# A change to a kernel

A Trainium2 kernel in Tile. Each change is traced through the code before it is run; then its result is given, and at the end why.

## The inputs

From the reference program:

~~~python
D_MODEL = 1024
BATCH = 1
SEQ = 256
DEPTH = 2
N_MIXERS = 2
ATTN_HEADS = 16
ATTN_HEAD_DIM = D_MODEL // ATTN_HEADS
ROT_DIM = ATTN_HEAD_DIM // 4
ROPE_THETA = 500000.0
MOBA_BLOCK = 256
MOBA_TOPK = 3
Q_CHUNK = 64
MLSTM_HEADS = 8
MLSTM_QK_DIM = D_MODEL // (2 * MLSTM_HEADS)
MLSTM_V_DIM = D_MODEL // MLSTM_HEADS
MLSTM_CHUNK = 64
GATE_SOFTCAP = 15.0
MLSTM_IN_WIDTH = 2 * MLSTM_HEADS * MLSTM_QK_DIM + MLSTM_HEADS * MLSTM_V_DIM + D_MODEL + 2 * MLSTM_HEADS
D_FF = ((8 * D_MODEL + 3 * 256 - 1) // (3 * 256)) * 256
RMS_EPS = 1e-6
kernel_name = "hybrid_moba_mlstm_swiglu"
_drawn_inputs = setup_inputs
def setup_inputs(seed: int = 0) -> dict:
    key = jax.random.key(seed)
    ks = jax.random.split(key, 16)
    n_attn = (DEPTH + 1) // 2
    n_mlstm = DEPTH // 2
    out_scale = (2 * DEPTH) ** -0.5
    def dense(k, shape, fan_in, scale=1.0):
        return jax.random.normal(k, shape, jnp.float32) * (scale * fan_in ** -0.5)
    def gain(k, shape):
        return 1.0 + 0.02 * jax.random.normal(k, shape, jnp.float32)
    x = jax.random.normal(ks[0], (BATCH, SEQ, D_MODEL), jnp.float32)
    attn_norm = gain(ks[1], (n_attn, D_MODEL))
    attn_w_qkv = dense(ks[2], (n_attn, D_MODEL, 3 * D_MODEL), D_MODEL)
    attn_w_o = dense(ks[3], (n_attn, D_MODEL, D_MODEL), D_MODEL, out_scale)
    mlstm_norm = gain(ks[4], (n_mlstm, D_MODEL))
    mlstm_w_in = dense(ks[5], (n_mlstm, D_MODEL, MLSTM_IN_WIDTH), D_MODEL)
    i_bias = 0.1 * jax.random.normal(ks[6], (n_mlstm, MLSTM_HEADS), jnp.float32)
    f_bias = (jnp.linspace(3.0, 6.0, MLSTM_HEADS, dtype=jnp.float32)[None, :]
              + 0.1 * jax.random.normal(ks[7], (n_mlstm, MLSTM_HEADS), jnp.float32))
    mlstm_b_gates = jnp.concatenate([i_bias, f_bias], axis=-1)
    mlstm_head_norm = gain(ks[8], (n_mlstm, D_MODEL))
    mlstm_w_out = dense(ks[9], (n_mlstm, D_MODEL, D_MODEL), D_MODEL, out_scale)
    ffn_norm = gain(ks[10], (DEPTH, D_MODEL))
    ffn_w_gate_up = dense(ks[11], (DEPTH, D_MODEL, 2 * D_FF), D_MODEL)
    ffn_w_down = dense(ks[12], (DEPTH, D_FF, D_MODEL), D_FF, out_scale)
    final_norm = gain(ks[13], (D_MODEL,))
    return {"x": x, "attn_norm": attn_norm, "attn_w_qkv": attn_w_qkv, "attn_w_o": attn_w_o,
            "mlstm_norm": mlstm_norm, "mlstm_w_in": mlstm_w_in, "mlstm_b_gates": mlstm_b_gates,
            "mlstm_head_norm": mlstm_head_norm, "mlstm_w_out": mlstm_w_out,
            "ffn_norm": ffn_norm, "ffn_w_gate_up": ffn_w_gate_up, "ffn_w_down": ffn_w_down,
            "final_norm": final_norm}
def setup_inputs(seed=0):
    import zlib
    import numpy as np
    out = dict(_drawn_inputs(seed))
    spreads = {}
    factors = {'attn_norm': 8.0,
     'mlstm_norm': 4.339,
     'mlstm_head_norm': 8.0,
     'ffn_norm': 4.773,
     'final_norm': 2.739}
    for name, (base, spread) in spreads.items():
        noise = np.random.default_rng([zlib.crc32(name.encode()), seed]).standard_normal(out[name].shape)
        drawn = base * np.exp(spread * noise) if base else spread * noise
        out[name] = __import__('jax').numpy.asarray(drawn.astype(out[name].dtype))
    for name, factor in factors.items():
        out[name] = (out[name] * factor).astype(out[name].dtype)
    return out
~~~

## The kernel

This version passes the check below. Parts that the changes do not touch are left out, as marked.

~~~python
from contextlib import ExitStack
import concourse.bass as bass
import concourse.tile as tile
from concourse import mybir
from concourse._compat import with_exitstack
F32 = mybir.dt.float32
F32R = mybir.dt.float32r
BF16 = mybir.dt.bfloat16
AF = mybir.ActivationFunctionType
ALU = mybir.AluOpType
PSUM = bass.MemoryType.PSUM
P = 128
S = 256
NF = 8
# ... lines 15 to 23 stand in the diff
def unit_names():
# ... lines 25 to 31 stand in the diff
        for j in range(4, NJ):
            while nd <= j - LAG and j >= 6:
                n.append((f"d{l}", nd // 2, nd % 2))
# ... lines 35 to 43 stand in the diff
    nc = tc.nc
    names = unit_names()
    index = {n: i for i, n in enumerate(names)}
    const = ctx.enter_context(tc.tile_pool(name="const", bufs=1))
    raw_pool = ctx.enter_context(tc.tile_pool(name="raw", bufs=RAW))
    w_pool = ctx.enter_context(tc.tile_pool(name="wsplit", bufs=8))
    xp = ctx.enter_context(tc.tile_pool(name="xp", bufs=1))
    sm = ctx.enter_context(tc.tile_pool(name="small", bufs=2))
    ps_pool = ctx.enter_context(tc.tile_pool(name="ps", bufs=4, space=PSUM))
    acc_pool = ctx.enter_context(tc.tile_pool(name="acc", bufs=4, space=PSUM))
    ctx.enter_context(tc.manual_schedule(engines={mybir.EngineType.PE}))
    def ps_tile():
        return ps_pool.tile([P, 512], F32, name="ps", tag="ps")
    def acc_tile():
        return acc_pool.tile([P, 512], F32, name="acc", tag="acc")
    warm = const.tile([P, S], BF16, name="warm")
    nc.gpsimd.memset(warm, 0.0)
    wps = acc_tile()
    for _ in range(WARM):
        nc.tensor.matmul(wps[:, 0:S], lhsT=warm[:, 0:P], rhs=warm, start=True, stop=True)
    dummy = const.tile([P, 1], F32, name="dummy")
# ... lines 65 to 101 stand in the diff
        prefetch(c + 1 + look)
        return split[c]
    tcos = tab_t[:, C_COS:C_COS + S]
    tsin = tab_t[:, C_SIN:C_SIN + S]
    amask = tab_t[:, C_AMASK:C_AMASK + S]
    ident = tab_t[:, C_ID:C_ID + P]
    meancol = const.tile([P, 1], F32, name="meancol")
    nc.gpsimd.memset(meancol, 1.0 / 1024.0)
    mhalf = const.tile([P, 2], F32, name="mhalf")
    nc.gpsimd.memset(mhalf, -0.5)
    def mm(o, lhsT, rhs, start, stop):
        nc.tensor.matmul(o, lhsT=lhsT, rhs=rhs, start=start, stop=stop, skip_group_check=True)
    def mm3(o, a, b, start, stop):
        mm(o, a[0], b[0], start, False)
        mm(o, a[0], b[1], False, False)
        mm(o, a[1], b[0], False, stop)
    class Norm:
        def __init__(self, col):
            self.col = col
# ... lines 121 to 126 stand in the diff
            nc.vector.scalar_tensor_tensor(out=self.l[:, f], in0=X[:, f], scalar=wc,
                                           in1=self.h[:, f].bitcast(F32), op0=ALU.mult, op1=ALU.subtract)
        def square(self, f):
            if self.ssum is None:
                self.ssum = sm.tile([P, S], F32, name="ssum", tag="ssum", bufs=1)
                nc.gpsimd.tensor_mul(self.ssum, X[:, f], X[:, f])
            else:
                sq = sm.tile([P, S], F32, name="sq", tag="sq")
                nc.gpsimd.tensor_mul(sq, X[:, f], X[:, f])
                nc.gpsimd.tensor_add(self.ssum, self.ssum, sq)
        def mean(self):
            ms = acc_tile()
            for t in range(2):
                mm(ms[:, t:t + 1], self.ssum[:, t * P:(t + 1) * P], meancol, True, True)
            self.r = sm.tile([P, 2], F32, name="r", tag="r")
            nc.vector.tensor_scalar(self.r, ms[:, 0:2], EPS, None, op0=ALU.add)
            nc.gpsimd.tensor_tensor(out=self.r, in0=self.r, in1=mhalf, op=ALU.pow)
        def rows(self):
            pb = acc_tile()
            for t in range(2):
                nc.tensor.transpose(pb[:, t * P:(t + 1) * P], self.r[:, t:t + 1].to_broadcast([P, P]), ident)
            self.R = sm.tile([P, S], F32, name="R", tag="R")
            nc.scalar.copy(self.R, pb[:, 0:S])
        def R2(self):
            return self.R.unsqueeze(1).to_broadcast([P, 2, S])
        def x(self, f):
# ... lines 153 to 212 stand in the diff
    fin = {}
    def final_part(b):
        xs = X[:, 2 * b:2 * b + 2].rearrange("p f t -> p (f t)")
        if b in (0, 3):
            fin[b] = sm.tile([P, 512], F32, name="fss", tag=f"fss{b}", bufs=1)
            nc.scalar.activation(fin[b], xs, AF.Square)
        else:
            sq = sm.tile([P, 512], F32, name="fsq", tag="fsq", bufs=1)
            nc.scalar.activation(sq, xs, AF.Square)
# ... lines 222 to 224 left out
        ms = ps_tile()
# ... lines 226 to 233 left out
        pb = ps_tile()
        for t in range(2):
            nc.tensor.transpose(pb[:, t * P:(t + 1) * P], r[:, t:t + 1].to_broadcast([P, P]), ident)
        for f in range(NF):
            nc.vector.scalar_tensor_tensor(out=X[:, f], in0=X[:, f], scalar=vt[:, V_FINAL + f:V_FINAL + f + 1],
                                           in1=pb[:, 0:S], op0=ALU.mult, op1=ALU.mult)
            if f % 2:
# ... lines 241 to 254 stand in the diff
        nc.vector.tensor_sub(u[:, 512:1024], mv, u[:, 0:512].bitcast(F32))
        st = pool.tile([P, 2, 768], F32R, name="stk", tag="stk", bufs=bufs)
        for hh in range(2):
            r = slice(hh * 64, hh * 64 + 64)
            nc.sync.dma_start(out=st[0:64, hh].bitcast(F32), in_=u[r, 0:768].bitcast(F32))
            nc.sync.dma_start(out=st[64:128, hh, 0:512].bitcast(F32), in_=u[r, 512:1024].bitcast(F32))
            nc.sync.dma_start(out=st[64:128, hh, 512:768].bitcast(F32), in_=u[r, 0:256].bitcast(F32))
        return st
    def dots(o, T, a0, na, m0, nm):
        a = T[:, 256 + a0:256 + a0 + na]
        mm(o, a, T[:, m0:m0 + nm], True, False)
        mm(o, a, T[:, 512 + m0:512 + m0 + nm], False, True)
    with ExitStack() as actx:
        ap = actx.enter_context(tc.tile_pool(name="attn", bufs=3))
        ap1 = actx.enter_context(tc.tile_pool(name="attn1", bufs=1))
# ... lines 270 to 273 left out
        VT = ap1.tile([P, 2, 16, P], F32R, name="VT")
        swap = [8 + i if i < 8 else i - 8 if i < 16 else i for i in range(32)]
        st = {}
        def rotary(hp, bank):
            b3 = bank.rearrange("p (g t) -> p g t", g=2)
            qk = ap.tile([P, 512], F32, name="qk", tag="qk", bufs=2)
# ... lines 280 to 286 left out
        def v_evict(n0, banks):
            for t in range(2):
                src = banks[t].rearrange("p (h two d) -> p h two d", two=2, d=64)
                dst = VT[:, t, n0 * 8:n0 * 8 + 8].rearrange("p (h two) d -> p h two d", two=2)
                for o in range(2):
                    hs, ls = slice(o * 64, o * 64 + 64), slice(64 - o * 64, 128 - o * 64)
                    nc.scalar.activation(dst[:, :, o, hs], src[:, :, o], AF.Copy, scale=n.r[:, t:t + 1])
                    nc.vector.scalar_tensor_tensor(out=dst[:, :, o, ls], in0=src[:, :, o], scalar=n.r[:, t:t + 1],
# ... lines 295 to 342 stand in the diff
                nc.scalar.copy(o[r, :], po[q, hh * S:(hh + 1) * S])
                nc.vector.tensor_add(o[r, :], po[r, hh * S:(hh + 1) * S], o[r, :])
            oh = ap.tile([P, S], F32R, name="oh", tag="oh", bufs=2)
            ol = ap.tile([P, S], F32R, name="ol", tag="ol", bufs=2)
# ... lines 347 to 404 stand in the diff
            t = fp.tile([P, 512], F32, name="tgu", tag="tgu", bufs=2)
            nc.vector.tensor_mul(t.rearrange("p (g t) -> p g t", g=2), bank.rearrange("p (g t) -> p g t", g=2),
                                 n.R2())
            s = fp.tile([P, S], F32, name="sil", tag="sil", bufs=2)
            nc.scalar.activation(s, t[:, 0:S], AF.Silu)
            hd = fp.tile([P, S], F32, name="hd", tag="hd", bufs=2)
            nc.vector.tensor_mul(hd, s, t[:, S:512])
            hh = fp.tile([P, S], F32R, name="hh", tag="hh", bufs=7)
            hl = fp.tile([P, S], F32R, name="hl", tag="hl", bufs=7)
            nc.scalar.copy(hh, hd)
            nc.vector.tensor_sub(hl, hd, hh.bitcast(F32))
            hid[j] = (hh, hl)
        banks = first_block(f"gu{l}", n)
        for j in range(4):
            post(j, banks[j])
        acc = []
        def down(j):
            if not acc:
                acc.extend(acc_tile() for _ in range(4))
            out_tiles(acc, unit(f"d{l}", j // 2, j % 2), hid.pop(j), j == 0, False)
        nd = 0
        for j in range(4, NJ):
# ... lines 427 to 439 stand in the diff
        mp = mctx.enter_context(tc.tile_pool(name="ml", bufs=2))
        m1 = mctx.enter_context(tc.tile_pool(name="ml1", bufs=1))
        gw = m1.tile([P, NF, 16], F32, name="gw")
        nc.scalar.dma_start(out=gw, in_=wg)
        gwh = m1.tile([P, NF, 16], F32R, name="gwh")
        gwl = m1.tile([P, NF, 16], F32R, name="gwl")
# ... lines 446 to 458 stand in the diff
        nc.gpsimd.memset(VV[:, :, :, 128:129].bitcast(F32), 1.0)
        nc.gpsimd.memset(VV[:, :, :, 257:258].bitcast(F32), 0.0)
        og = m1.tile([P, 2, 1024], F32, name="og")
        banks = first_block("mqk", n)
        mst = {}
        for hp in range(4):
            qkt = m1.tile([P, 512], F32, name=f"mqk{hp}")
# ... lines 466 to 473 left out
        def v_evict2(i, banks):
            for t in range(2):
                src = banks[t].rearrange("p (h d) -> p h d", d=P)
                vh = VV[:, t, 4 * i:4 * i + 4, 0:P]
                vl = VV[:, t, 4 * i:4 * i + 4, 129:257]
                nc.scalar.activation(vh, src, AF.Copy, scale=n.r[:, t:t + 1])
                nc.vector.scalar_tensor_tensor(out=vl, in0=src, scalar=n.r[:, t:t + 1], in1=vh.bitcast(F32),
                                               op0=ALU.mult, op1=ALU.subtract)
        G = m1.tile([P, 2, 16], F32, name="G")
        logf = m1.tile([P, 2, 8], F32, name="logf")
# ... lines 484 to 490 stand in the diff
                nc.vector.scalar_tensor_tensor(out=G[:, t], in0=tp[:, t * 16:(t + 1) * 16], scalar=n.r[:, t:t + 1],
                                               in1=vt[:, V_BIAS:V_BIAS + 16], op0=ALU.mult, op1=ALU.add)
            nc.scalar.activation(G, G, AF.Tanh, scale=1.0 / 15.0)
            nc.vector.tensor_scalar(G, G, 15.0, None, op0=ALU.mult)
            gf = G[:, :, 8:16]
            e = m1.tile([P, 2, 8], F32, name="ge")
            nc.vector.scalar_tensor_tensor(out=e, in0=gf, scalar=-1.0, in1=gf, op0=ALU.mult, op1=ALU.max)
            nc.scalar.activation(e, e, AF.Exp, scale=-1.0)
# ... lines 499 to 506 left out
            nc.vector.tensor_scalar(p, z2, 2.0 / 17.0, None, op0=ALU.mult)
            for c in (15, 13, 11, 9, 7, 5, 3, 1):
                nc.vector.scalar_tensor_tensor(out=p, in0=p, scalar=2.0 / c, in1=z2 if c > 1 else z, op0=ALU.add,
                                               op1=ALU.mult)
            nc.vector.scalar_tensor_tensor(out=logf, in0=gf, scalar=0.0, in1=p, op0=ALU.min, op1=ALU.subtract)
        zrow = m1.tile([8, S], F32, name="zrow")
        nc.gpsimd.memset(zrow, 0.0)
# ... lines 514 to 525 stand in the diff
            rows = m1.tile([8, 512], F32, name="rows", tag="rows")
            nc.scalar.copy(rows, rp[0:8, :])
            nc.vector.tensor_tensor_scan(mrow, rows[:, 0:S], rows[:, S:512], 0.0, ALU.add, ALU.max)
            for t in range(2):
                sl = slice(t * P, (t + 1) * P)
                nc.vector.tensor_tensor_scan(frow[:, sl], rows[:, sl], zrow[:, sl], 0.0, ALU.add, ALU.add)
            nc.vector.tensor_sub(frow, frow, mrow)
            nc.scalar.copy(AR[0:8, P:384], frow)
            nc.scalar.copy(AR[0:8, 0:P], frow[:, P:S])
# ... lines 535 to 546 stand in the diff
            E = mp.tile([P, 384], F32, name="E", tag="E", bufs=2)
            for i, b in enumerate((1, 0, 2)):
                nc.scalar.activation(E[:, i * P:(i + 1) * P], ep[:, i * P:(i + 1) * P], AF.Exp,
# ... lines 550 to 555 stand in the diff
            dots(sp[:, 0:P], T, P, P, P, P)
            nc.vector.scalar_tensor_tensor(out=E, in0=sp[:, 0:384], scalar=0.125, in1=E, op0=ALU.mult, op1=ALU.mult)
            ph = mp.tile([P, 384], F32R, name="mph", tag="mph", bufs=3)
            pl = mp.tile([P, 384], F32R, name="mpl", tag="mpl", bufs=3)
            nc.scalar.copy(ph, E)
# ... lines 561 to 586 stand in the diff
            ym[h] = y
        yt = {}
        def heads_c(h):
            y = ym.pop(h)
# ... lines 591 to 598 stand in the diff
                                           op1=ALU.subtract)
            yt[h] = (yh, yl)
        def o_evict(i, banks):
            rh = sm.tile([P, 2], F32, name="rh", tag="rh")
            nc.vector.tensor_scalar(rh, n.r, 0.5, None, op0=ALU.mult)
            for t in range(2):
# ... lines 605 to 637 stand in the diff
    import numpy as np
    t = np.zeros((P, C_END), np.float32)
    pos = np.arange(S, dtype=np.float32)
    inv = np.float32(500000.0) ** (-np.arange(0, 16, 2, dtype=np.float32) / np.float32(16))
    ang = pos[:, None] * inv.astype(np.float32)[None, :]
    cos, sin = np.cos(ang).T, np.sin(ang).T
# ... lines 644 to 652 left out
    t[:, C_EMASK:C_EMASK + S] = np.tile(np.where(i <= j, 0.0, -30000.0), (1, 2))
# ... lines 654 to 659 left out
def _chunks(d):
# ... lines 661 to 663 left out
    def pair(a, ca, cb, h):
        u = np.stack([cols(a, ca, ca + P), cols(a, cb, cb + P)], axis=2)
        return u[:, 4 * h:4 * h + 4].reshape(P, 1024)
    def wide(a, c0, i, h):
        k = (i % 2) * 4 + h * 2
        return cols(a, c0 + (i // 2) * 512, c0 + (i // 2) * 512 + 512)[:, k:k + 2].reshape(P, 1024)
    def rows(a, i, h):
        return a[(2 * i + h) * P:(2 * i + h + 1) * P]
# ... lines 672 to 694 stand in the diff
    return np.stack(out)
def kernel(**inputs):
    import numpy as np
    import concourse.bacc as bacc
    from concourse.bass_utils import run_bass_kernel_spmd
    d = {k: np.asarray(v) for k, v in inputs.items()}
    def col(v):
        return v.reshape(8, P).T
# ... lines 703 to 723 left out
~~~

## The check

Each version is built for the chip and then run in the instruction-level simulator with its race detector on. The run must end, and the outputs must be finite and agree with the reference within bounds. A version can fail by a data race, a semaphore race, a deadlock, NaN or inf, wrong values, a read of memory that it has not written, or a refusal by the build. The simulator fills memory that was never written with NaN and refuses most reads of bytes that still belong to an earlier tile. Tile gives a tile its slot at its first write; tiles of one tag take their slots in the order in which the code first writes them, while other ready work may be reordered; a deadlock over slots is found when the kernel is built. The race detector takes semaphore waits and drains, with what follows from them, as order. Queue order serves between TensorE's matmuls and transposes, except in the row-tile case below; on another engine it does not order a compute instruction's write after an earlier compute instruction's read, whatever the distance. It also counts as data races, when nothing orders them, two engines on one PSUM bank and 32-partition quadrant, reads included; two matmuls from different row tiles of one tiling mode into one bank and quadrant; and two Pool instructions in which different Q7 cores both read or both write the same 16 partitions, the cores being counted from each operand's start partition. A wait on an engine's compute instruction covers its earlier compute instructions. Most reads of SBUF or PSUM bytes last written under another tensor's name are refused, padding included.

## Change 1, to the kernel above

~~~diff
--- before.py
+++ after.py
@@ -15,9 +15,9 @@
 NJ = 22
 EPS = 1e-6
 LOOK = 4
-RAW = 6
+RAW = 4
 LAG = 5
-WARM = 40
+WARM = 20
 C_COS, C_SIN, C_AMASK, C_ID = 0, 256, 512, 768
 C_EMASK, C_TRIU, C_TRIS, C_ID2, C_END = 896, 1152, 1280, 1408, 1416
 V_ATTN, V_FFN0, V_MLSTM, V_FFN1, V_FINAL, V_HEAD, V_BIAS, V_END = 0, 8, 16, 24, 32, 40, 48, 64
@@ -25,7 +25,7 @@
     def each(name, ids):
         return [(name, i, h) for i in ids for h in range(2)]
     def outer(name):
-        return [(name, i, h) for h in range(2) for i in range(4)]
+        return [(name + "*", k, 0) for k in range(NF)]
     def ffn(l):
         n = outer(f"gu{l}")
         nd = 0
@@ -35,9 +35,10 @@
                 nd += 1
             n += each(f"gu{l}", [j])
         return n + [(f"d{l}", i // 2, i % 2) for i in range(nd, NJ)]
-    n = each("aqk", range(4)) + each("av", range(2)) + each("aqk", range(4, 8)) + each("av", range(2, 4))
+    n = outer("aqk") + each("av", (0, 1)) + each("aqk", (4, 5, 6)) + each("av", (2, 3)) + each("aqk", (7,))
     n += each("ao", range(4)) + ffn(0)
-    n += outer("mqk") + each("mv", range(4)) + each("mo", range(4)) + each("mout", range(4)) + ffn(1)
+    n += outer("mqk") + each("mv", (0, 1)) + each("mo", (0, 1)) + each("mv", (2, 3)) + each("mo", (2, 3))
+    n += each("mout", range(4)) + ffn(1)
     return n
 @with_exitstack
 def trunk_kernel(ctx: ExitStack, tc: tile.TileContext, x, w, wg, vec, tab, out):
@@ -65,37 +66,33 @@
     nc.scalar.activation(dummy, warm[:, 0:1], AF.Exp)
     X = xp.tile([P, NF, S], F32, name="X")
     vt = const.tile([P, V_END], F32, name="vt")
-    tab_t = const.tile([P, C_EMASK], F32, name="tab_t")
+    tab_t = const.tile([P, C_END], F32, name="tab_t")
     raws = []
     split = {}
-    pieces = {0: 4, 1: 2}
     def load(upto):
         while len(raws) < min(upto, len(names)):
             c = len(raws)
             raw = raw_pool.tile([P, 1024], F32, name="raw", tag="raw")
-            step = 1024 // min(pieces.get(c, 1), 2)
-            for o in range(0, 1024, step):
-                nc.sync.dma_start(out=raw[:, o:o + step], in_=w[c][:, o:o + step])
-                if c < 2:
-                    f = (2 * c + o // step) * 2
-                    nc.sync.dma_start(out=X[:, f:f + 2], in_=x[:, f:f + 2])
+            o = 0
+            if c == 0:
+                nc.sync.dma_start(out=raw[:, 0:S], in_=w[c][:, 0:S])
+                o = S
+            if c < NF:
+                nc.sync.dma_start(out=X[:, c], in_=x[:, c])
+            nc.sync.dma_start(out=raw[:, o:], in_=w[c][:, o:])
+            if c == 3:
+                nc.sync.dma_start(out=tab_t, in_=tab)
             raws.append(raw)
     def prefetch(upto):
         for c in range(len(split), min(upto, len(names))):
-            load(c + RAW)
+            load(c + RAW - 1)
             wh = w_pool.tile([P, 1024], F32R, name="wh", tag="wh")
             wl = w_pool.tile([P, 1024], F32R, name="wl", tag="wl")
-            step = 1024 // pieces.get(c, 1)
-            for o in range(0, 1024, step):
-                sl = slice(o, o + step)
+            for sl in (slice(0, S), slice(S, 1024)) if c == 0 else (slice(0, 1024),):
                 nc.scalar.copy(wh[:, sl], raws[c][:, sl])
                 nc.vector.tensor_sub(wl[:, sl], raws[c][:, sl], wh[:, sl].bitcast(F32))
-                if c < 2:
-                    k = 2 * (c * 2 + o // 512)
-                    if o % 512 == 0:
-                        n0.feed(k)
-                    if (o + step) % 512 == 0:
-                        n0.feed(k + 1)
+                if c < NF and sl.start == 0:
+                    n0.feed(c)
             split[c] = (wh, wl)
     def unit(name, i, h, look=LOOK):
         c = index[(name, i, h)]
@@ -121,6 +118,7 @@
             self.h = xp.tile([P, NF, S], F32R, name="xh", tag="xh")
             self.l = xp.tile([P, NF, S], F32R, name="xl", tag="xl")
             self.ssum = None
+            self.order = ExitStack()
         def feed(self, f):
             wc = vt[:, self.col + f:self.col + f + 1]
             nc.scalar.activation(self.h[:, f], X[:, f], AF.Copy, scale=wc)
@@ -153,60 +151,88 @@
             return (self.h[:, f], self.l[:, f])
         def xt(self, f, t):
             return (self.h[:, f, t * P:(t + 1) * P], self.l[:, f, t * P:(t + 1) * P])
-    def pair_block(name, ids, banks, n, wk, look=LOOK):
-        us = {}
-        for k in wk:
-            for i, b in zip(ids, banks):
-                if (i, k // 4) not in us:
-                    us[i, k // 4] = unit(name, i, k // 4, look)
-                u = us[i, k // 4]
+    def pair_block(name, i, n, bank):
+        for k in range(NF):
+            if k % 4 == 0:
+                u = unit(name, i, k // 4)
+            for g in range(2):
+                o = (k % 4) * S + g * P
+                mm3(bank[:, g * S:(g + 1) * S], (u[0][:, o:o + P], u[1][:, o:o + P]), n.x(k),
+                    k == 0 and g == 0, k == NF - 1)
+            yield
+    def first_block(name, n):
+        banks = [ps_tile() for _ in range(4)]
+        for k in range(NF):
+            u = unit(name + "*", k, 0)
+            for i in range(4):
                 for g in range(2):
-                    o = (k % 4) * S + g * P
-                    mm3(b[:, g * S:(g + 1) * S], (u[0][:, o:o + P], u[1][:, o:o + P]), n.x(k),
+                    o = i * S + g * P
+                    mm3(banks[i][:, g * S:(g + 1) * S], (u[0][:, o:o + P], u[1][:, o:o + P]), n.x(k),
                         k == 0 and g == 0, k == NF - 1)
-    def first_block(name, n, nb=4, outer=True):
-        banks = [ps_tile() for _ in range(nb)]
-        if outer:
-            pair_block(name, range(nb), banks, n, range(7))
-            n.mean()
-            pair_block(name, range(nb), banks, n, range(7, 8))
-        else:
-            for i in range(nb):
-                pair_block(name, [i], [banks[i]], n, range(8))
-                if i == 1:
-                    n.mean()
-        n.rows()
+            if k == 0:
+                n.order.close()
+            if k == 5:
+                n.mean()
+            if k == 6:
+                n.rows()
         return banks
-    def tok_block(name, i0, n):
+    def tok_block(name, i0, n, evict):
         banks = [acc_tile() for _ in range(2)]
-        for hf in range(2):
-            for k in range(4):
-                if k % 2 == 0:
-                    u = unit(name, i0 + hf, k // 2)
-                for t in range(2):
-                    wh, wl = (a[:, (k % 2) * 512:(k % 2 + 1) * 512] for a in u)
-                    mm3(banks[t], n.xt(hf * 4 + k, t), (wh, wl), hf == 0 and k == 0, hf == 1 and k == 3)
-            yield banks
+        for k in range(NF):
+            if k % 2 == 0:
+                u = unit(name, i0 + k // 4, k // 2 % 2)
+            for t in range(2):
+                wh, wl = (a[:, (k % 2) * 512:(k % 2 + 1) * 512] for a in u)
+                mm3(banks[t], n.xt(k, t), (wh, wl), k == 0, k == NF - 1)
+                yield
+        evict(i0 // 2, banks)
+    class Stream:
+        def __init__(self, *gens):
+            self.gens = list(gens)
+        def fill(self, steps):
+            while steps > 0 and self.gens:
+                ready, gen = self.gens[0]
+                if not ready():
+                    return
+                if next(gen, self) is self:
+                    self.gens.pop(0)
+                else:
+                    steps -= 1
+    def always():
+        return True
     def out_tiles(acc, u, rhs, first, last, fs=range(NF)):
         for f in fs:
             o = f * P
             mm3(acc[f // 2][:, (f % 2) * S:(f % 2 + 1) * S], (u[0][:, o:o + P], u[1][:, o:o + P]), rhs,
                 first and f % 2 == 0, last)
+    def out_steps(acc, name, i, src):
+        for b in range(4):
+            if b == 0:
+                if i == 0:
+                    acc.extend(acc_tile() for _ in range(4))
+                u, rhs = unit(name, i // 2, i % 2), src.pop(i)
+            out_tiles(acc, u, rhs, i == 0, False, fs=(2 * b, 2 * b + 1))
+            yield
     def residual(acc, b):
         xs = X[:, 2 * b:2 * b + 2].rearrange("p f t -> p (f t)")
         nc.vector.tensor_add(xs, xs, acc[b])
     def finish(acc, steps, col):
         n = Norm(col) if col is not None else None
+        if n is not None:
+            n.order.enter_context(
+                tc.manual_schedule(engines={mybir.EngineType.DVE, mybir.EngineType.Activation}))
         for b in range(4):
             for i, (u, rhs) in enumerate(steps):
                 out_tiles(acc, u, rhs, False, i == len(steps) - 1, fs=(2 * b, 2 * b + 1))
             residual(acc, b)
             if n is None:
                 final_part(b)
-            else:
-                n.feed(2 * b)
-                n.feed(2 * b + 1)
+            elif b > 0:
+                n.feed(2 * b - 2)
+                n.feed(2 * b - 1)
         if n is not None:
+            n.feed(6)
+            n.feed(7)
             for f in range(NF):
                 n.square(f)
         return n
@@ -241,14 +267,10 @@
                 nc.sync.dma_start(out=out[:, f - 1:f + 1], in_=X[:, f - 1:f + 1])
     n = n0 = Norm(V_ATTN)
     nc.sync.dma_start(out=vt, in_=vec)
-    load(2)
-    nc.sync.dma_start(out=tab_t, in_=tab[:, 0:C_EMASK])
-    prefetch(2)
+    prefetch(NF - 1)
     for f in range(NF):
         n.square(f)
-    banks = first_block("aqk", n, outer=False)
-    tab2 = const.tile([P, C_END - C_EMASK], F32, name="tab2")
-    nc.scalar.dma_start(out=tab2, in_=tab[:, C_EMASK:C_END])
+    banks = first_block("aqk", n)
     def stacks(pool, mv, bufs, ubufs=2):
         u = pool.tile([P, 1024], F32R, name="u", tag="u", bufs=ubufs)
         nc.scalar.copy(u[:, 0:512], mv)
@@ -295,48 +317,49 @@
                                                    in1=dst[:, :, o, hs].bitcast(F32), op0=ALU.mult,
                                                    op1=ALU.subtract)
         pr = {}
-        def scores(hp):
-            T = st.pop(hp)
-            for hh in range(2):
-                sc = ps_tile()
-                dots(sc[:, 0:P], T[:, hh], 0, P, 0, P)
-                dots(sc[:, P:384], T[:, hh], P, P, 0, S)
-                mx = sm.tile([P, 2], F32, name="mx", tag="mx")
-                ss = sm.tile([P, 2], F32, name="ss", tag="ss")
-                pt = ap.tile([P, 384], F32, name="p", tag="p", bufs=4)
-                for t, sl, ms in ((0, slice(0, P), slice(P, S)), (1, slice(P, 384), slice(0, S))):
-                    nc.vector.tensor_tensor_reduce(out=pt[:, sl], in0=sc[:, sl], in1=amask[:, ms], scale=-0.125,
-                                                   scalar=3.0e38, op0=ALU.add, op1=ALU.min,
-                                                   accum_out=mx[:, t:t + 1])
-                    nc.scalar.activation(pt[:, sl], pt[:, sl], AF.Exp, bias=mx[:, t:t + 1], scale=-1.0,
-                                         accum_out=ss[:, t:t + 1])
-                nc.vector.reciprocal(ss, ss)
-                for t, sl in ((0, slice(0, P)), (1, slice(P, 384))):
-                    nc.gpsimd.tensor_scalar(pt[:, sl], pt[:, sl], ss[:, t:t + 1], None, op0=ALU.mult)
-                pr[2 * hp + hh] = pt
+        def scores(h):
+            T = st[h // 2][:, h % 2]
+            sc = ps_tile()
+            dots(sc[:, 0:P], T, 0, P, 0, P)
+            dots(sc[:, P:384], T, P, P, 0, S)
+            mx = sm.tile([P, 2], F32, name="mx", tag="mx", bufs=3)
+            ss = sm.tile([P, 2], F32, name="ss", tag="ss", bufs=3)
+            pt = ap.tile([P, 384], F32, name="p", tag="p", bufs=4)
+            for t, sl, ms in ((0, slice(0, P), slice(P, S)), (1, slice(P, 384), slice(0, S))):
+                nc.vector.tensor_tensor_reduce(out=pt[:, sl], in0=sc[:, sl], in1=amask[:, ms], scale=-0.125,
+                                               scalar=3.0e38, op0=ALU.add, op1=ALU.min, accum_out=mx[:, t:t + 1])
+                nc.scalar.activation(pt[:, sl], pt[:, sl], AF.Exp, bias=mx[:, t:t + 1], scale=-1.0,
+                                     accum_out=ss[:, t:t + 1])
+            nc.vector.reciprocal(ss, ss)
+            for t, sl in ((0, slice(0, P)), (1, slice(P, 384))):
+                nc.gpsimd.tensor_scalar(pt[:, sl], pt[:, sl], ss[:, t:t + 1], None, op0=ALU.mult)
+            pr[h] = pt
         pT = {}
-        def transposes(hp):
-            for h in (2 * hp, 2 * hp + 1):
-                pt = pr.pop(h)
-                tp = ps_tile()
-                for i in range(3):
-                    nc.tensor.transpose(tp[:, i * P:(i + 1) * P], pt[:, i * P:(i + 1) * P], ident)
-                ph = ap.tile([P, 384], F32R, name="ph", tag="ph", bufs=3)
-                pl = ap.tile([P, 384], F32R, name="pl", tag="pl", bufs=3)
-                nc.scalar.copy(ph, tp[:, 0:384])
-                nc.vector.tensor_sub(pl, tp[:, 0:384], ph.bitcast(F32))
-                pT[h] = (ph, pl)
+        def transposes(h):
+            pt = pr.pop(h)
+            tp = ps_tile()
+            for i in range(3):
+                nc.tensor.transpose(tp[:, i * P:(i + 1) * P], pt[:, i * P:(i + 1) * P], ident)
+            ph = ap.tile([P, 384], F32R, name="ph", tag="ph", bufs=3)
+            pl = ap.tile([P, 384], F32R, name="pl", tag="pl", bufs=3)
+            nc.scalar.copy(ph, tp[:, 0:384])
+            nc.vector.tensor_sub(pl, tp[:, 0:384], ph.bitcast(F32))
+            pT[h] = (ph, pl)
         ot = {}
-        def values(hp):
-            po = ps_tile()
-            for hh in range(2):
-                h = 2 * hp + hh
-                c = hh * S
-                a = pT.pop(h)
-                mm(po[:, c:c + S], VT[:, 0, h], a[0][:, 0:S], True, False)
-                mm(po[:, c:c + S], VT[:, 0, h], a[1][:, 0:S], False, False)
-                mm(po[:, c + P:c + S], VT[:, 1, h], a[0][:, S:384], False, False)
-                mm(po[:, c + P:c + S], VT[:, 1, h], a[1][:, S:384], False, True)
+        pair = {}
+        def values(h):
+            hp, hh = h // 2, h % 2
+            if hh == 0:
+                pair[hp] = ps_tile()
+            po = pair[hp]
+            c = hh * S
+            a = pT.pop(h)
+            mm(po[:, c:c + S], VT[:, 0, h], a[0][:, 0:S], True, False)
+            mm(po[:, c:c + S], VT[:, 0, h], a[1][:, 0:S], False, False)
+            mm(po[:, c + P:c + S], VT[:, 1, h], a[0][:, S:384], False, False)
+            mm(po[:, c + P:c + S], VT[:, 1, h], a[1][:, S:384], False, True)
+            if hh == 0:
+                return
             o = ap.tile([P, S], F32, name="o", tag="o", bufs=2)
             for hh in range(2):
                 r, q = slice(hh * 64, hh * 64 + 64), slice(64 - hh * 64, 128 - hh * 64)
@@ -347,58 +370,24 @@
             nc.scalar.copy(oh, o)
             nc.vector.tensor_sub(ol, o, oh.bitcast(F32))
             ot[hp] = (oh, ol)
-        acc = []
-        def wo(hp):
-            if not acc:
-                acc.extend(acc_tile() for _ in range(4))
-            out_tiles(acc, unit("ao", hp // 2, hp % 2), ot.pop(hp), hp == 0, False)
         def qk(hp):
             b = ps_tile()
-            pair_block("aqk", [hp], [b], n, range(8))
+            yield from pair_block("aqk", hp, n, b)
             rotary(hp, b)
         for hp in range(4):
             rotary(hp, banks[hp])
-        for b in tok_block("av", 0, n):
-            pass
-        v_evict(0, b)
-        qk(4)
-        scores(0)
-        qk(5)
-        scores(1)
-        transposes(0)
-        qk(6)
-        scores(2)
-        transposes(1)
-        values(0)
-        qk(7)
-        scores(3)
-        transposes(2)
-        values(1)
-        for i, b in enumerate(tok_block("av", 2, n)):
-            if i == 0:
-                scores(4)
-                transposes(3)
-                values(2)
-        v_evict(1, b)
-        wo(0)
-        scores(5)
-        transposes(4)
-        values(3)
-        wo(1)
-        scores(6)
-        transposes(5)
-        values(4)
-        wo(2)
-        scores(7)
-        transposes(6)
-        values(5)
-        wo(3)
-        transposes(7)
-        values(6)
-        wo(4)
-        values(7)
-        wo(5)
-        n = finish(acc, [(unit("ao", 3, i), ot.pop(6 + i)) for i in range(2)], V_FFN0)
+        acc = []
+        main = Stream((always, tok_block("av", 0, n, v_evict)), *[(always, qk(hp)) for hp in (4, 5, 6)],
+                      (always, tok_block("av", 2, n, v_evict)), (always, qk(7)),
+                      *[((lambda hp=hp: hp in ot), out_steps(acc, "ao", hp, ot)) for hp in range(7)])
+        main.fill(14)
+        for i in range(16 + 5):
+            for f, h, q in ((scores, i, 1), (transposes, i - 2, 1), (values, i - 5, 2)):
+                if 0 <= h < 16:
+                    f(h)
+                main.fill(q)
+        main.fill(99)
+        n = finish(acc, [(unit("ao", 3, 1), ot.pop(7))], V_FFN0)
     def ffn(l, n, fp, col):
         hid = {}
         def post(j, bank):
@@ -427,13 +416,15 @@
             while nd <= j - LAG and j >= 6:
                 down(nd)
                 nd += 1
-            b = ps_tile() if j > 5 else acc_tile()
-            pair_block(f"gu{l}", [j], [b], n, range(8))
+            b = ps_tile() if j > 4 else acc_tile()
+            for _ in pair_block(f"gu{l}", j, n, b):
+                pass
             post(j, b)
-        while nd < NJ - 2:
+        last = (NJ - 1,) if col is not None else (NJ - 2, NJ - 1)
+        while nd < last[0]:
             down(nd)
             nd += 1
-        return finish(acc, [(unit(f"d{l}", j // 2, j % 2), hid.pop(j)) for j in (NJ - 2, NJ - 1)], col)
+        return finish(acc, [(unit(f"d{l}", j // 2, j % 2), hid.pop(j)) for j in last], col)
     with tc.tile_pool(name="ffn0", bufs=2) as fp:
         n = ffn(0, n, fp, V_MLSTM)
     with ExitStack() as mctx:
@@ -446,13 +437,13 @@
         nc.scalar.copy(gwh, gw)
         nc.vector.tensor_sub(gwl, gw, gwh.bitcast(F32))
         emask = m1.tile([P, S], BF16, name="emask")
-        nc.gpsimd.tensor_copy(emask, tab2[:, 0:S])
+        nc.gpsimd.tensor_copy(emask, tab_t[:, C_EMASK:C_EMASK + S])
         idb = m1.tile([P, P], BF16, name="idb")
         nc.gpsimd.tensor_copy(idb, ident)
-        triu = tab2[:, C_TRIU - C_EMASK:C_TRIU - C_EMASK + P]
-        tris = tab2[:, C_TRIS - C_EMASK:C_TRIS - C_EMASK + P]
+        triu = tab_t[:, C_TRIU:C_TRIU + P]
+        tris = tab_t[:, C_TRIS:C_TRIS + P]
         sel = m1.tile([P, 8], F32R, name="sel")
-        nc.gpsimd.tensor_copy(sel, tab2[:, C_ID2 - C_EMASK:C_ID2 - C_EMASK + 8])
+        nc.gpsimd.tensor_copy(sel, tab_t[:, C_ID2:C_ID2 + 8])
         AR = m1.tile([P, 384], F32R, name="AR")
         nc.gpsimd.memset(AR.bitcast(F32), 0.0)
         VV = m1.tile([P, 2, 8, 258], F32R, name="VV")
@@ -484,7 +475,7 @@
         bias = m1.tile([P, 3, 8], F32, name="bias")
         em = m1.tile([P, 2, 8], F32, name="em")
         def gates_1():
-            tp = acc_tile()
+            tp = ps_tile()
             for t in range(2):
                 nc.tensor.transpose(tp[:, t * 16:(t + 1) * 16], graw[:, t * P:(t + 1) * P], ident[0:16, 0:16])
             for t in range(2):
@@ -514,12 +505,12 @@
         mrow = m1.tile([8, S], F32, name="mrow")
         frow = m1.tile([8, S], F32, name="frow")
         def gates_2():
-            fp = acc_tile()
+            fp = ps_tile()
             mm(fp[:, 0:16], triu, logf.rearrange("p a b -> p (a b)"), True, True)
             mm(fp[:, 16:24], tris, logf[:, 0], True, True)
             nc.vector.tensor_sub(bias[:, 0:2], G[:, :, 0:8], fp[:, 0:16].rearrange("p (a b) -> p a b", a=2))
             nc.vector.tensor_add(bias[:, 2], G[:, 0, 0:8], fp[:, 16:24])
-            rp = acc_tile()
+            rp = ps_tile()
             for t in range(2):
                 nc.tensor.transpose(rp[0:8, t * P:(t + 1) * P], logf[:, t], ident)
                 nc.tensor.transpose(rp[0:8, S + t * P:S + (t + 1) * P], G[:, t, 0:8], ident)
@@ -535,12 +526,12 @@
             nc.vector.tensor_sub(AR[32:40, P:384], frow, AR[0:8, P:384].bitcast(F32))
             nc.vector.tensor_sub(AR[32:40, 0:P], frow[:, P:S], AR[0:8, 0:P].bitcast(F32))
         def gates_3():
-            mp_ = acc_tile()
+            mp_ = ps_tile()
             for t in range(2):
                 nc.tensor.transpose(mp_[:, t * 8:(t + 1) * 8], mrow[:, t * P:(t + 1) * P], ident[0:8, 0:8])
             nc.scalar.activation(em.rearrange("p a b -> p (a b)"), mp_[:, 0:16], AF.Exp, scale=-2.0)
         pmat = {}
-        def heads_a(h):
+        def heads_e(h):
             ep = ps_tile()
             mm(ep[:, 0:384], sel[:, h:h + 1].to_broadcast([P, P]), AR, True, False)
             mm(ep[:, 0:S], idb, emask, False, True)
@@ -550,6 +541,9 @@
                                      bias=bias[:, b, h:h + 1])
             if h % 2 == 0:
                 mst["now"] = stacks(mp, mst[h // 2], 2, 1)
+            pmat[h] = E
+        def heads_a(h):
+            E = pmat[h]
             T = mst["now"][:, h % 2]
             sp = ps_tile()
             dots(sp[:, P:384], T, 0, P, 0, S)
@@ -561,26 +555,30 @@
             nc.vector.tensor_sub(pl, E, ph.bitcast(F32))
             pmat[h] = (ph, pl)
         ym = {}
-        def heads_b(h):
-            ph, pl = pmat.pop(h)
-            hp_ = mp.tile([P, 2, 129], F32, name="hpre", tag="hpre", bufs=2)
+        hpre = {}
+        def heads_b(h, t):
+            if t == 0:
+                hpre[h] = (mp.tile([P, 2, 129], F32, name="hpre", tag="hpre", bufs=2),
+                           sm.tile([P, 8], F32, name="hsc", tag="hsc", bufs=3))
+            ph, pl = pmat[h]
+            hp_, sc = hpre[h]
             sq = mp.tile([P, P], F32, name="hsq", tag="hsq", bufs=1)
-            sc = sm.tile([P, 8], F32, name="hsc", tag="hsc", bufs=3)
             ssq, d2, rs = sc[:, 0:2], sc[:, 2:4], sc[:, 4:6]
-            for t, blocks in ((0, ((P, 0),)), (1, ((S, 0), (0, 1)))):
-                nb = ps_tile()
-                for i, (o, s) in enumerate(blocks):
-                    mm(nb[:, 0:258], ph[:, o:o + P], VV[:, s, h], i == 0, False)
-                    mm(nb[:, 0:258], pl[:, o:o + P], VV[:, s, h], False, i == len(blocks) - 1)
-                nc.scalar.copy(hp_[:, t], nb[:, 128:257])
-                nc.vector.tensor_add(hp_[:, t, 1:129], nb[:, 0:P], hp_[:, t, 1:129])
-                nc.scalar.activation(sq, hp_[:, t, 1:129], AF.Square, scale=128.0 ** -0.5,
-                                     accum_out=ssq[:, t:t + 1])
+            blocks = ((P, 0),) if t == 0 else ((S, 0), (0, 1))
+            nb = ps_tile()
+            for i, (o, s) in enumerate(blocks):
+                mm(nb[:, 0:258], ph[:, o:o + P], VV[:, s, h], i == 0, False)
+                mm(nb[:, 0:258], pl[:, o:o + P], VV[:, s, h], False, i == len(blocks) - 1)
+            nc.scalar.copy(hp_[:, t], nb[:, 128:257])
+            nc.vector.tensor_add(hp_[:, t, 1:129], nb[:, 0:P], hp_[:, t, 1:129])
+            nc.scalar.activation(sq, hp_[:, t, 1:129], AF.Square, scale=128.0 ** -0.5, accum_out=ssq[:, t:t + 1])
+            if t == 0:
+                return
             nc.vector.tensor_mul(d2, hp_[:, :, 0], hp_[:, :, 0])
             nc.vector.tensor_tensor(out=d2, in0=d2, in1=em[:, :, h], op=ALU.max)
             nc.vector.scalar_tensor_tensor(out=rs, in0=d2, scalar=EPS, in1=ssq, op0=ALU.mult, op1=ALU.add)
             nc.gpsimd.tensor_tensor(out=rs, in0=rs, in1=mhalf, op=ALU.pow)
-            y = mp.tile([P, 2, P], F32, name="y", tag="y", bufs=2)
+            y = mp.tile([P, 2, P], F32, name="y", tag="y", bufs=3)
             for t in range(2):
                 nc.vector.scalar_tensor_tensor(out=y[:, t], in0=hp_[:, t, 1:129], scalar=rs[:, t:t + 1],
                                                in1=og[:, t, h * P:(h + 1) * P], op0=ALU.mult, op1=ALU.mult)
@@ -591,8 +589,8 @@
             tp = ps_tile()
             for t in range(2):
                 nc.tensor.transpose(tp[:, t * P:(t + 1) * P], y[:, t], ident)
-            yh = mp.tile([P, S], F32R, name="yh", tag="yh", bufs=2)
-            yl = mp.tile([P, S], F32R, name="yl", tag="yl", bufs=2)
+            yh = mp.tile([P, S], F32R, name="yh", tag="yh", bufs=3)
+            yl = mp.tile([P, S], F32R, name="yl", tag="yl", bufs=3)
             hn = vt[:, V_HEAD + h:V_HEAD + h + 1]
             nc.scalar.activation(yh, tp[:, 0:S], AF.Copy, scale=hn)
             nc.vector.scalar_tensor_tensor(out=yl, in0=tp[:, 0:S], scalar=hn, in1=yh.bitcast(F32), op0=ALU.mult,
@@ -605,33 +603,25 @@
                 o = og[:, t, i * 512:(i + 1) * 512]
                 nc.scalar.activation(o, banks[t], AF.Tanh, scale=rh[:, t:t + 1])
                 nc.vector.tensor_scalar(o, o, 0.5, 0.5, op0=ALU.mult, op1=ALU.add)
-        def seq(gen, *fs):
-            for b, f in zip(gen, fs):
-                if f:
-                    f()
-            return b
-        v_evict2(0, seq(tok_block("mv", 0, n), gates_1, None))
-        v_evict2(1, seq(tok_block("mv", 2, n), gates_2, None))
+        acc = []
+        main = Stream((always, tok_block("mv", 0, n, v_evict2)), (always, tok_block("mo", 0, n, o_evict)),
+                      (always, tok_block("mv", 2, n, v_evict2)), (always, tok_block("mo", 2, n, o_evict)),
+                      *[((lambda h=h: h in yt), out_steps(acc, "mout", h, yt)) for h in range(7)])
+        main.fill(8)
+        gates_1()
+        main.fill(10)
+        gates_2()
+        main.fill(6)
         gates_3()
-        heads_a(0)
-        o_evict(0, seq(tok_block("mo", 0, n), lambda: heads_a(1), None))
-        heads_b(0)
-        o_evict(1, seq(tok_block("mo", 2, n), lambda: heads_a(2), lambda: heads_b(1)))
-        acc = [acc_tile() for _ in range(4)]
-        def wout(h):
-            out_tiles(acc, unit("mout", h // 2, h % 2), yt.pop(h), h == 0, False)
-        heads_a(3)
-        heads_c(0)
-        for h in range(8):
-            if h + 4 < 8:
-                heads_a(h + 4)
-            if h + 2 < 8:
-                heads_b(h + 2)
-            if h + 1 < 8:
-                heads_c(h + 1)
-            if h < 6:
-                wout(h)
-        n = finish(acc, [(unit("mout", 3, i), yt.pop(6 + i)) for i in range(2)], V_FFN1)
+        main.fill(2)
+        for i in range(8 + 3):
+            for f, h, q in ((heads_c, i - 3, 1), (heads_e, i, 2), (lambda h: heads_b(h, 0), i - 2, 1),
+                            (heads_a, i, 2), (lambda h: heads_b(h, 1), i - 2, 1)):
+                if 0 <= h < 8:
+                    f(h)
+                main.fill(q)
+        main.fill(99)
+        n = finish(acc, [(unit("mout", 3, 1), yt.pop(7))], V_FFN1)
     with tc.tile_pool(name="ffn1", bufs=2) as fp:
         ffn(1, n, fp, None)
 def _tables():
@@ -672,23 +662,27 @@
     wq, wo = d["attn_w_qkv"][0], d["attn_w_o"][0]
     wi, wu = d["mlstm_w_in"][0], d["mlstm_w_out"][0]
     out = []
+    pairs = {"aqk": (wq, 1024, 0), "mqk": (wi, 0, 512)}
+    for l in range(2):
+        pairs[f"gu{l}"] = (d["ffn_w_gate_up"][l], 0, 2816)
     for n, i, h in unit_names():
-        if n == "aqk":
-            c = pair(wq, 1024 + i * P, i * P, h)
+        if n.endswith("*"):
+            a, ca, cb = pairs[n[:-1]]
+            c = np.stack([a[i * P:(i + 1) * P, c0:c0 + 512].reshape(P, 4, P) for c0 in (ca, cb)], axis=2)
+            c = c.reshape(P, 1024)
+        elif n in pairs:
+            a, ca, cb = pairs[n]
+            c = pair(a, ca + i * P, cb + i * P, h)
         elif n == "av":
             c = wide(wq, 2048, i, h)
         elif n == "ao":
             c = rows(wo, i, h)
-        elif n == "mqk":
-            c = pair(wi, i * P, 512 + i * P, h)
         elif n == "mv":
             c = wide(wi, 1024, i, h)
         elif n == "mo":
             c = wide(wi, 2048, i, h)
         elif n == "mout":
             c = rows(wu, i, h)
-        elif n.startswith("gu"):
-            c = pair(d["ffn_w_gate_up"][int(n[2])], i * P, 2816 + i * P, h)
         else:
             c = rows(d["ffn_w_down"][int(n[1])], i, h)
         out.append(c)
~~~

### Trace

1. The diff, in order.
- Constants: RAW 6→4 (`raw` slots), WARM 40→20.
- `unit_names`: outer units become `(name+"*", k, 0)` for k 0..7; the `av`/`aqk` and `mv`/`mo` orders change.
- `tab_t` widens to C_END; `tab2` goes.
- `load`/`prefetch`: X comes in one f per unit, `tab` at c == 3, look-ahead `load(c + RAW - 1)`.
- `Norm` gains `order`; `pair_block` and `tok_block` become generators; `first_block` is k-outer, with `mean` at k = 5 and `rows` at k = 6.
- `Stream`, `out_steps`, and a manual DVE/Activation schedule in `finish`.
- `scores`, `transposes` and `values` go per head, and `main` drives `av`, `qk` and `ao`.
- ffn: `ps_tile() if j > 4`, and a shorter `last` list.
- mLSTM: tables from `tab_t`, gates on ps tiles, `heads_e` split out, `heads_b` per t, y/yh/yl bufs 3, a second `main`.
- `_chunks` packs the starred units.

2. Is each raw tile loaded before its split? `prefetch(7)`: trip c = 0 loads raws 0..2, and c = 6 calls `load(9)`, so raws 0..8 and X[:, 0..7] are written. The eight `n.square(f)` therefore read written X. Raw c+2 takes the slot of c-2, already split. For c = 0 the DMAs cover [0,256) and [256,1024), matching the two split slices. Closed.

3. Is every f fed? c = 0..6 feed 0..6; `unit("aqk*", 3, 0)` runs `prefetch(8)`, which feeds 7 before k = 7 reads it. In `wsplit`, the split of unit 8 at k = 4 takes slot 0, whose last reader was k = 0. Closed by PE program order.

4. Do the starred chunk columns match? `_chunks` stacks (P, 4, 2, P), so block i, side g starts at i*256 + g*128. The kernel reads `o = i * S + g * P`. They match.

5. Table reads: the DMA of the whole `tab` at c == 3 writes all 1416 columns under the name `tab_t`, before `ident` at k = 6 and `triu`, `tris` and `sel` in the mLSTM. The bytes of `tab2` move there unchanged. `raw` frees 8 KiB, while y, yh and yl add 1 KiB each. Space closes.

6. `tok_block`: k = 0, 2, 4, 6 ask for units (i0,0), (i0,1), (i0+1,0), (i0+1,1), the order in `unit_names`. It yields 16 times; the 17th `next` runs `evict`, returns the sentinel and pops the generator at no step cost. Correct.

7. Attention by hand. `main.fill(14)` leaves 2 `av` steps. Each i then spends up to 4.
- i = 0: `av` finishes, `v_evict(0)` runs, `qk(4)` takes 2 steps.
- i = 2: `qk(4)` finishes, `rotary(4)` runs. `scores(8)` at i = 8 therefore finds `st[4]`.
- i = 10: the second `av` finishes and `v_evict(1)` runs; `values(8)` at i = 13 follows it.
- i = 12: `qk(7)` reaches step 8, then `rotary(7)`, before `scores(14)` at i = 14.
The stack depth in `rotary` is in left-out lines and is not judged.

8. Next in the stream at i = 12 is `((lambda hp=hp: hp in ot), out_steps(acc, "ao", hp, ot))` for hp = 0. `values(1)` at i = 6 stored `ot[0]`, so `ready()` is true. The first `next` runs b = 0: `acc.extend(...)`, then `u, rhs = unit(name, i // 2, i % 2), src.pop(i)`. Here `src` is `ot`, so `ot[0]` is removed. `out_tiles` fills f = 0, 1 and the generator yields.

9. Does the second step run? `fill` evaluates `ready, gen = self.gens[0]` and `if not ready(): return` before every step, not only before the first. `0 in ot` is now False. `values` stores each pair once and never stores 0 again. So `fill` returns without advancing, at i = 12 and at every later call. `main.fill(99)` also returns at once. No line replaces the predicate after the start.

10. Consequence. For `ao` only hp = 0, b = 0 is issued by the stream. Pairs 1..6 never reach the output projection, and acc[1], acc[2] and acc[3] get nothing from pair 0 either. `finish(acc, [(unit("ao", 3, 1), ot.pop(7))], V_FFN0)` finds `ot[7]` (`values(15)`, i = 20) and adds only pair 7. Its `out_tiles(acc, u, rhs, False, ...)` carries no start, so acc[1..3] are written without any start matmul of their own.

11. What do those matmuls add to? The Trainium skill's PSUM page states that a matmul without `first_mm` adds where the written bit is set and overwrites where it is clear. The acc slots earlier held full 512-column `av` groups and the small `mean` and `rows` results. Where bits remain set, old finite `av` sums are added; elsewhere pair 7 alone stands. Whether the simulator counts that accumulation as a read of another tile's bytes cannot be settled from the printed lines. The matmul names acc only as its output, and `residual` afterwards reads bytes written under acc's own name.

12. Does the stall deadlock instead? `fill` is Python at build time, so it only omits instructions. The `oh`/`ol` tiles of pairs 1..6 have no PE reader and free after their DVE and Activation accesses. `unit("ao", 3, 1)` makes `prefetch` split the rest of the skipped units in index order; unread wh/wl tiles free likewise, and four later splits leave its own slot among the 8 alone. No cycle appears.

13. The mLSTM stream has the same shape: `(lambda h=h: h in yt)` with `src.pop(i)` on `yt`. After one `mout` step it stalls too, leaving heads 1..6 out; `finish` pops `yt[7]`, which `heads_c(7)` stored at i = 10. Its generators for `mv` and `mo` use `always` and complete.

14. Remaining places. `heads_a` reads `E = pmat[h]` left by `heads_e(h)` one call earlier in the same i. `heads_b` reads the pair that `heads_a` stored two trips before; both t halves write `hpre` before y reads it. In the ffn, `last` has one entry when `col` is set, and the `while nd < last[0]` loop covers 17..20. `order` is closed after the k = 0 products; the builder's handling of its overlap with the pool exits is not shown.

15. Weighing. The stall is certain on every schedule and drops six of eight head pairs and most of a seventh from the attention projection, and the same again in the mLSTM. Even acc[0], properly started, holds only pairs 0 and 7, so the numbers are far off. The forecast is finite but wrong values, with a refusal of the unstarted accumulation as the main alternative.

Verdict before the run: it gives wrong values (chance of passing: 4 in 100).

### Result

The version read memory that it had not written, or went out of bounds.

~~~text
RuntimeError: Attempt to read data for psum tensor acc_1350 (id: 45) accessed memory that's potentially conflicting with
  - acc_523 (line 59, id: 9)
~~~

## Trying a fix

Steps 8 to 11 found it. The bytes of acc_1350 still counted as acc_523's (line 59) fit the banks left without a start. A started stream must stay ready; one line in `fill` supplies that for `ot` and `yt`, keeping `pop`.

~~~diff
--- before.py
+++ after.py
@@ -195,4 +195,5 @@
                 if not ready():
                     return
+                self.gens[0] = (always, gen)
                 if next(gen, self) is self:
                     self.gens.pop(0)
~~~

All 28 `ao` steps and all 28 `mout` steps now run, so every acc bank gets its start. The new risk is a slot deadlock: `oh` and `ol` have two slots, and pair 2 waits for `ao` step 0 at i = 12, but pair 4's `values` comes later. `yh` has three, and head 3 at i = 6 follows head 0's use at i = 5. Both close by count; faults in later code remain possible. Chance of passing: 85 in 100.

The patched version passed the check.

The run confirms that keeping a started generator ready ends the refusal; the patched version was not run on a chip. The line cures the fault for `ot` and `yt` alike, since both streams go through `fill`, though no run tested either stream alone. It adds no engine order and gives up no part of the change. The slot deadlock that the forecast weighed did not occur. Its count was short by a trip: all four `ao` steps of pair 0 read its `oh` and `ol`, so their slots are free only after the fourth, at i = 13, which is still before `values(9)` of pair 4 at i = 14.

## Why change 1 failed

A matmul without start adds where the written bit is set, by the Trainium skill's PSUM page, and adding reads the old word. The check refuses most reads of bytes last written under another tensor's name. Likely the refused read was such an addition in one of the three banks left without a start, though the message does not name the instruction.

Before the change, `wo` was plain calls in a fixed order: `hp == 0` opened all four banks with start, and no test was repeated after `ot.pop(hp)`.

A chip would be harmed: no error is raised there, six pairs and most of pair 0 are missing, and stale sums are added wherever bits are set (not run).

The trace in hindsight. Steps 8 to 10 found the stall and even that `acc[1..3] are written without any start matmul of their own`. Step 11 then went wrong: it held that whether the accumulation counts as a read of another tile's bytes "cannot be settled from the printed lines". It had just cited the rule that settles it: where the bit is set the matmul adds, so it must read the old word.

`mm3(..., first and f % 2 == 0, last)` in `out_tiles`, which `finish` calls with `first` False, together with `av` groups that cover all 512 columns of earlier `acc` tiles, pointed to a refusal before any value could be compared. Step 15 named that refusal only as the alternative to wrong values.

Step 14 is slightly off: from i = 2 on, a `heads_b` call stands between `heads_e(h)` and `heads_a(h)`, harmlessly. Step 1 is off too, also harmlessly: `tok_block` was already a generator (`yield banks`), and the place of its yields and the `evict` call are new.

Step 13's stall on `h in yt` has the same cause; the patched version removes it with the same line.

To carry over. When a ready test guards a generator that changes what the test reads, here by popping the key, check whether the test runs again after the first step. If PSUM steps are thereby skipped, find the first matmul on each bank: without start it reads whatever an earlier tile left wherever the written bits are set.
